# A change to a kernel

A Trainium2 kernel in Tile. Each change is traced through the code before it is run; then its result is given, and at the end why.

## The inputs

From the reference program:

~~~python
D_MODEL = 1024
BATCH = 1
SEQ = 256
DEPTH = 2
D_MIX = D_MODEL
GLA_HEADS = 4
GLA_DK = 64
GLA_DV = 128
GLA_QK = GLA_HEADS * GLA_DK
GLA_WIDTH = GLA_HEADS * GLA_DV
GLA_LOWRANK = 16
GLA_TAU = 16.0
GLA_CHUNK = 64
SSD_HEADS = 8
SSD_HEADDIM = 64
SSD_WIDTH = SSD_HEADS * SSD_HEADDIM
SSD_GROUPS = 2
SSD_STATE = 64
SSD_BC = SSD_GROUPS * SSD_STATE
SSD_CONV = 4
SSD_CONV_DIM = SSD_WIDTH + 2 * SSD_BC
SSD_CHUNK = 128
D_FF = 3584
N_EXPERTS = 8
TOP_K = 2
EPS = 1e-6
IN_SIZES = (GLA_QK, GLA_QK, GLA_WIDTH, GLA_WIDTH, GLA_LOWRANK,
            SSD_WIDTH, SSD_WIDTH, SSD_BC, SSD_BC, SSD_HEADS)
IN_SPLITS = [int(s) for s in np.cumsum(IN_SIZES)[:-1]]
D_IN_PROJ = int(sum(IN_SIZES))
kernel_name = "hybrid_gla_ssd_adaln_moe_trunk"
~~~

The reference program's inputs, by name, type and shape:

~~~text
x: float32 [1, 256, 1024]
c: float32 [1, 1024]
ada_w: float32 [2, 1024, 6144]
ada_b: float32 [2, 6144]
norm1_w: float32 [2, 1024]
w_in: float32 [2, 1024, 2840]
gla_a_w: float32 [2, 16, 256]
gla_a_b: float32 [2, 256]
gla_norm_w: float32 [2, 128]
conv_w: float32 [2, 4, 768]
conv_b: float32 [2, 768]
dt_bias: float32 [2, 8]
a_log: float32 [2, 8]
d_skip: float32 [2, 8]
ssd_norm_w: float32 [2, 512]
w_out: float32 [2, 1024, 1024]
norm2_w: float32 [2, 1024]
ffn_w_gate: float32 [1, 1024, 3584]
ffn_w_up: float32 [1, 1024, 3584]
ffn_w_down: float32 [1, 3584, 1024]
router_w: float32 [1, 1024, 8]
moe_w_gate: float32 [1, 8, 1024, 3584]
moe_w_up: float32 [1, 8, 1024, 3584]
moe_w_down: float32 [1, 8, 3584, 1024]
final_norm_w: float32 [1024]
~~~

## The kernel

This version passes the check below. Parts that the changes do not touch are left out, as marked.

~~~python
from collections import deque
from contextlib import ExitStack
import concourse.bass as bass
import concourse.tile as tile
from concourse import mybir
from concourse._compat import with_exitstack
F = mybir.dt.float32
R = mybir.dt.float32r
BF = mybir.dt.bfloat16
I32 = mybir.dt.int32
U32 = mybir.dt.uint32
AF = mybir.ActivationFunctionType
OP = mybir.AluOpType
AX = mybir.AxisListType
P = 128
# ... lines 16 to 18 left out
FF = 3584
FC = 512
NFC = FF // FC
NE = 8
# ... lines 23 to 29 left out
HALF = P // 2
# ... lines 31 to 43 left out
def trunk(ctx: ExitStack, tc: tile.TileContext, a: dict, out: bass.AP):
    nc = tc.nc
    pe, dve, act, pool, sp = nc.tensor, nc.vector, nc.scalar, nc.gpsimd, nc.sync
    const = ctx.enter_context(tc.tile_pool(name="const", bufs=1))
    wpool = ctx.enter_context(tc.tile_pool(name="wpool", bufs=NH))
    main = ctx.enter_context(tc.tile_pool(name="main", bufs=1))
# ... lines 50 to 52 left out
    def nm(s):
        uid[0] += 1
        return f"{s}_{uid[0]}"
    def ps_mm():
        return psum.tile([P, 512], F, name=nm("mm"), tag="mm", bufs=3)
    def ps_t():
        return psum.tile([P, 512], F, name=nm("pt"), tag="t", bufs=1)
# ... lines 60 to 71 left out
    debts, slots, inuse = deque(), deque(f"s{i}" for i in range(NH)), deque()
# ... lines 73 to 85 left out
        held = {taken[i] for i in raws}
# ... lines 87 to 97 left out
    def free_order(tags):
# ... lines 99 to 101 left out
        return sorted(tags, key=lambda g: last[g])
    def pump():
        n = len(raws)
        while n < len(extra) and state["dma"] < len(plan):
            i = state["dma"]
            kind, what, shape = plan[i]
            state["dma"] += 1
            if kind == "bar":
                continue
            if kind == "ada":
                l, j, k = what
                view = a["ada_w"][l, k * 256:(k + 1) * 256, j * D:(j + 1) * D].rearrange("(k p) n -> p k n", p=P)
            elif kind == "adah":
# ... lines 115 to 123 left out
            if i > 9 and late:
                late.popleft()()
# ... lines 126 to 131 left out
    def split_half(r, shape, i):
        n = shape[0] // 2
        src = r[:, i * n:(i + 1) * n]
# ... lines 135 to 143 left out
        act.activation(h, src, AF.Copy)
        dve.tensor_tensor(lo, src, h.bitcast(F), op=OP.subtract)
        return i * n, n, h, lo
    def split_whole(r, shape):
        n = shape[0] // 2
        (g0, h), (g1, lo) = slot(shape), slot(shape)
        act.activation(h, r, AF.Copy)
# ... lines 151 to 172 left out
    def fill(limit=99):
        while limit and (slots or state["spare"]) and state["next"] < len(plan):
            i = state["next"]
            kind, what, shape = plan[i]
            if kind == "bar":
# ... lines 178 to 181 left out
            if kind == "w":
# ... lines 183 to 201 left out
            elif kind == "ada" and state["debt"]:
# ... lines 203 to 205 left out
            elif kind == "ada":
# ... lines 207 to 214 left out
            n -= 1
            put_off.popleft()()
            put_off.popleft()()
    def pass_bar(limit=99):
        assert plan[state["next"]][0] == "bar"
        state["next"] += 1
        pump()
        fill(limit)
    def w_next():
        if state["lazy"] and not state["hold"]:
            fill()
        return ready.popleft()
    def w_done(more=True):
        slots.extend(inuse.popleft())
        if later:
            finalize()
        tick()
        if more and not state["lazy"] and not state["hold"]:
            fill()
    first = main.tile([P, 512], F, name="first", tag="rt", bufs=2)
    prow, brow, c_rows, jp = first[:102, 0:P], first[:96, P:256], first[:DK, 256:384], first[:, 384:512].bitcast(I32)
    sp.dma_start(c_rows, a["c"].rearrange("b (k p) -> (b k) p", p=P))
    x = main.tile([P, 2, D], F, name="x")
    pool.iota(jp, pattern=[[1, P]], base=0, channel_multiplier=-1)
    ident = const.tile([P, P], F, name="ident")
    dve.tensor_scalar(ident, jp, 0.0, None, op0=OP.is_equal)
    mhalf = const.tile([P, 8], F, name="mhalf")
    pool.memset(mhalf, -0.5)
    euler = const.tile([P, 2], F, name="euler")
    pool.memset(euler, 2.718281828459045)
    ones = const.tile([P, 1], F, name="ones")
    pool.memset(ones, 1.0)
    dtb = const.tile([P, 3, NL, 8], F, name="dtb")
    gaw = const.tile([P, NL, 256], F, name="gaw", tag="gaw")[:25]
    pool.memset(gaw, 0.0)
    rw = const.tile([P, DK, NE], F, name="rw")
    sw = const.tile([P, NL, DK, 24], F, name="sw", tag="sw")
    def load_x():
        for t in range(2):
            sp.dma_start(x[:, t, :], a["x"][0, t * P:(t + 1) * P, :])
    def small_loads():
        act.dma_start(brow, a["ada_b"].rearrange("l (s p) -> (l s) p", p=P))
        r0 = 0
        for name, n in (("norm1_w", 16), ("norm2_w", 16), ("gla_norm_w", 2), ("ssd_norm_w", 8), ("conv_b", 12)):
            act.dma_start(prow[r0:r0 + n, :], a[name].rearrange("l (k p) -> (l k) p", p=P))
            r0 += n
        act.dma_start(prow[r0:r0 + 48, :], a["conv_w"].rearrange("l w (k p) -> (l w k) p", p=P))
    small_loads()
    late = deque()
    def load_late(dst, src):
        late.append(lambda: sp.dma_start(dst, src))
    def load_sw(l):
        load_late(sw[:, l, :, 0:16], a["w_in"][l, :, 1536:1552].rearrange("(k p) n -> p k n", p=P))
        load_late(sw[:, l, :, 16:24], a["w_in"][l, :, 2832:2840].rearrange("(k p) n -> p k n", p=P))
    load_sw(0)
    for i, name in enumerate(("dt_bias", "a_log", "d_skip")):
        load_late(dtb[:, i], dram(a[name], 0, [[0, P], [8, NL], [1, 8]]))
    load_late(gaw[0:16], a["gla_a_w"].rearrange("l r d -> r l d"))
    load_late(gaw[24:25], a["gla_a_b"].rearrange("l (o d) -> o l d", o=1))
    load_sw(1)
    load_late(rw, a["router_w"][0].rearrange("(k p) e -> p k e", p=P))
    s_col = const.tile([P, DK], F, name="s_col")
    negA = const.tile([P, NL, 8], F, name="negA")
    pcol = const.tile([P, 102], F, name="pcol")
    bcol = const.tile([P, 2, 6, DK], F, name="bcol")
    mods = const.tile([P, NL, 6, DK], F, name="mods")
    msum = const.tile([P, NL, 6, DK], F, name="msum")
# ... lines 282 to 290 stand in the diff
    def pc(base, l, per, k):
        i = base + l * per + k
        return pcol[:, i:i + 1]
    def make_cols():
        p = ps_mm()
        pe.transpose(p[:, :102], prow, ident[:102, :102])
        pe.transpose(p[:, 128:224], brow, ident[:96, :96])
        act.activation(pcol, p[:, :102], AF.Copy)
        act.activation(bcol.rearrange("p l j k -> p (l j k)"), p[:, 128:224], AF.Copy)
    wide = {}
    accs = big("ada", [2, 2, 512])
    n_acc = [0]
    def ada_acc():
        n_acc[0] ^= 1
        return accs[:, n_acc[0]]
    def mult_add(acc, w, k):
        if k == 0:
            dve.tensor_scalar(acc, w, s_col[:, k:k + 1], None, op0=OP.mult)
        else:
            dve.scalar_tensor_tensor(acc, w, s_col[:, k:k + 1], acc, op0=OP.mult, op1=OP.add)
    def finalize():
        what = later.popleft()
        if what:
            ada_cols(*what)
            if what[2]:
                sums.popleft()
    def finalize_one():
        while later and not later[0]:
            later.popleft()
        if later:
            finalize()
    def ada_cols(l, j, hf):
        ks = slice(4 * hf, 4 * hf + 4)
        p = ps_t()
        for k in range(4):
            pe.transpose(p[:, k * P:(k + 1) * P], wide[l, j][:, hf, k * P:(k + 1) * P], ident)
        junk = main.tile([P, 512], F, name=nm("rt"), tag="rt", bufs=2)
        for k in range(4):
            act.activation(junk[:, k * P:(k + 1) * P], p[:, k * P:(k + 1) * P], AF.Copy,
                           accum_out=msum[:, l, j, 4 * hf + k:4 * hf + k + 1])
        dve.tensor_tensor(mods[:, l, j, ks], msum[:, l, j, ks], bcol[:, l, j, ks], op=OP.add)
    def ada_half_sum(l, j, hf, i, r):
        if (l, j) not in wide:
            wide[l, j] = ada_acc()
        for kk in range(4):
            mult_add(wide[l, j][:, hf], r[:, kk], 4 * i + kk)
    def ada_half_colsum(l, j, hf, p):
        for k in range(4):
            pe.matmul(p[:, k:k + 1], wide[l, j][:, hf, k * P:(k + 1) * P], ones, start=True, stop=True)
    def ada_half_cols(l, hf, p, mid=lambda: None):
        ks = slice(4 * hf, 4 * hf + 4)
        ada_half_colsum(l, 0, hf, p[:, 0:4])
        mid()
        dve.tensor_tensor(mods[:, l, 0:2, ks], p[:, 0:8].rearrange("p (j k) -> p j k", j=2), bcol[:, l, 0:2, ks],
                          op=OP.add)
    def ada_sum(l, j, i, r, kks=(0, 1)):
        if i == 0 and kks[0] == 0:
            ada_need(l, j - 2)
            wide[l, j] = ada_acc()
        acc = wide[l, j].rearrange("p h n -> p (h n)")
        for kk in kks:
            mult_add(acc, r[:, kk], 2 * i + kk)
        if i == 3 and kks[-1] == 1:
            sums.append(6 * l + j)
            later.extend([None] * 4 + [(l, j, 0), (l, j, 1)])
    def ada_need(l, j):
        while debts and 6 * debts[0][0][0] + debts[0][0][1] <= 6 * l + j:
# ... lines 358 to 360 left out
    def mm3(ps, xh, xl, wh, wl, start, stop):
        pe.matmul(ps, xh, wh, start=start, stop=False)
        pe.matmul(ps, xl, wh, start=False, stop=False)
        pe.matmul(ps, xh, wl, start=False, stop=stop)
    def new_row():
        return main.tile([P, D], F, name=nm("row"), tag="row", bufs=1)
    def row_half(row, col, hf, p):
# ... lines 368 to 370 left out
        act.activation(row[:, hf * 512:(hf + 1) * 512], p, AF.Copy)
    def row_bcast(col):
        row = new_row()
        for hf in range(2):
            row_half(row, col, hf, ps_mm())
# ... lines 376 to 401 left out
    def scaled(eng, tmp, src, scale, shift):
        for k in range(len(scale)):
            if eng is act and shift is None:
                act.activation(tmp[:, k], src[:, k], AF.Copy, scale=scale[k])
            elif eng is act:
                act.activation(tmp[:, k], src[:, k], AF.Identity, scale=scale[k], bias=shift[k])
            elif shift is None:
                dve.tensor_scalar(tmp[:, k], src[:, k], scale[k], None, op0=OP.mult)
            else:
                dve.tensor_scalar(tmp[:, k], src[:, k], scale[k], shift[k], op0=OP.mult, op1=OP.add)
    def split_tmp(src, scale):
        return main.tile([P, len(scale), src.shape[-1]], F, name=nm("sct"), tag="rt", bufs=2)
    def split_cols(dst_h, dst_l, src, scale, shift=None, eng=dve):
        tmp = split_tmp(src, scale)
        scaled(act, tmp, src, scale, shift)
        (dve.tensor_copy if eng is dve else lambda o, i: act.activation(o, i, AF.Copy))(dst_h, tmp)
        dve.tensor_tensor(dst_l, tmp, dst_h.bitcast(F), op=OP.subtract)
    def split_pair(a0, a1, mid=None):
# ... lines 420 to 424 left out
        for i in range(2):
            act.activation((a0, a1)[i][0], tmps[i], AF.Copy)
# ... lines 427 to 430 left out
        h = main.tile([P, DK, 256], R, name=nm("hTh"), tag="hTh")
# ... lines 432 to 439 left out
    def transpose4(src, hf, p):
        for k in range(4):
            kk = 4 * hf + k
            pe.transpose(p[:, k * P:(k + 1) * P], src[:, kk * P:(kk + 1) * P], ident)
# ... lines 444 to 454 left out
    def down_part(ys, t, xT, part, first, last, hfs=(0, 1)):
        k, wh, wl = part
        for hf in hfs:
            hs = slice(hf * 512, (hf + 1) * 512)
            mm3(ys[t][hf], xT[0][:, k, halves_of(t)], xT[1][:, k, halves_of(t)], wh[:, 0, hs], wl[:, 0, hs],
# ... lines 460 to 467 left out
    def handoff(ys, row, xT, k0s, norm, t0_work):
# ... lines 469 to 475 left out
        for hf in range(2):
            for i, part in enumerate(parts):
                down_part(ys, 0, xT, part, False, i == 3, (hf,))
            finalize_one()
            residual(ys[0], row, 0, hf)
# ... lines 481 to 483 left out
        for i, part in enumerate(parts):
            down_part(ys, 1, xT, part, False, i == 3, (0,))
# ... lines 486 to 491 left out
        residual(ys[1], row, 1, 0)
        for i, part in enumerate(parts):
            down_part(ys, 1, xT, part, False, i == 3, (1,))
# ... lines 495 to 498 left out
            if i == 1:
                pv = [norm_T(0, 0, dg0, ps_t()), norm_T(0, 1, dg0, ps_mm())]
        hT = new_hT()
        norm_split(pv, hT, 0, ams, sh)
        residual(ys[1], row, 1, 1)
# ... lines 504 to 514 left out
    am = const.tile([P, DK], F, name="am")
    rwa = const.tile([P, DK, NE], F, name="rwa")
    cst = const.tile([P, NE], F, name="cst")
    def router_consts():
        dve.scalar_tensor_tensor(am, mods[:, 1, 4], 1.0, pcol[:, 24:32], op0=OP.add, op1=OP.mult)
        dve.tensor_tensor(rwa, rw, am[:, :, None].to_broadcast([P, DK, NE]), op=OP.mult)
        p = ps_t()
# ... lines 522 to 526 left out
    def tok_part(ps, hT, t, part, base=0):
        k0, n, wh, wl = part
        for k in range(n):
            kk = base + k0 + k
            mm3(ps, hT[0][:, kk, halves_of(t)], hT[1][:, kk, halves_of(t)], wh[:, k], wl[:, k], kk == 0, kk == 7)
    def quarters(pss):
        return [p[:, h * 256:(h + 1) * 256] for p in pss for h in range(2)]
    def col_part(pss, hT, part, base=0, shared=False):
        k0, n, wh, wl = part
        for ct, ps in enumerate(pss):
            cs = slice(ct * P, (ct + 1) * P)
            for k in range(n):
                kk = base + k0 + k
                mm3(ps, wh[:, k, cs], wl[:, k, cs], hT[0][:, kk], hT[1][:, kk],
                    kk == 0 and not (shared and ct % 2), kk == 7 and not (shared and ct % 2 == 0))
    def first_t0(pss, held):
        def go(hT, mid):
            pss.extend([ps_mm(), ps_mm()])
# ... lines 545 to 561 left out
    def zeroed(mp):
# ... lines 563 to 569 left out
        pool.tensor_copy(alrT[0:1, 0:1], btri[0:1, 0:1])
# ... lines 571 to 577 left out
    def mixer(l, mp, zs, hT, pz, held):
        swh = mp.tile([P, DK, 24], R, name=nm("swh"), tag="swh")
        swl = mp.tile([P, DK, 24], R, name=nm("swl"), tag="swl")
        def small_split():
            act.activation(swh, sw[:, l], AF.Copy)
# ... lines 583 to 598 left out
        def x_done():
            for j in range(2):
                act.activation(xin[:, 2 * j:2 * j + 2, 3:259], px[j].rearrange("p (c t) -> p c t", c=2), AF.Copy)
        px, pq = None, []
        if l == 0:
# ... lines 604 to 611 left out
            def norm_half(i, pv):
                am = norm_cols(0, 0, 1, i)
                args = []
                for j in range(2):
                    k0 = 4 * i + 2 * j
                    args.append((hT[0][:, k0:k0 + 2], hT[1][:, k0:k0 + 2], pv[j],
# ... lines 618 to 621 left out
                split_pair(*args)
# ... lines 623 to 631 left out
            pc_ = ps_t()
# ... lines 633 to 635 left out
            pz.extend([ps_mm(), ps_mm()])
# ... lines 637 to 643 left out
            pc_ = ps_t()
            ada_half_colsum(0, 1, 1, pc_[:, 4:8])
            shared_part(pq, 0)
            pv = [norm_x(1, 0, ps_mm())]
            ada_half_cols(0, 1, pc_)
            pv.append(norm_x(1, 1, ps_t()))
# ... lines 650 to 658 left out
        psw = ps_t()
# ... lines 660 to 662 left out
        for t in range(2):
            act.activation(sz[:, t], pz[t], AF.Silu)
# ... lines 665 to 667 left out
        def delta():
            p = ps_t()
# ... lines 670 to 688 left out
        act.activation(xin[:, 4:6, 3:259], pbc.rearrange("p (c t) -> p c t", c=2), AF.Copy)
# ... lines 690 to 698 left out
        act.activation(xc[:, 0:4], xc[:, 0:4], AF.Silu)
        act.activation(xc[:, 4:6], xc[:, 4:6], AF.Silu)
# ... lines 701 to 703 left out
        pl = ps_t()
# ... lines 705 to 719 left out
        for j in range(2):
            act.activation(qkT[:, 2 * j:2 * j + 2].rearrange("p c t -> p (c t)"), pq[j], AF.Copy)
# ... lines 722 to 725 left out
        def x_tok(t, p):
            for ct in range(4):
                pe.transpose(p[:, ct * P:(ct + 1) * P], xc[:, ct, halves_of(t)], ident)
            act.activation(xtok[:, t], p, AF.Copy)
# ... lines 730 to 732 left out
        def v_part(ps, base):
            part = w_next()
            for t in range(2):
                tok_part(ps[t], hT, t, part, base)
            w_done()
        ees = []
        def decay(t, pcb):
            pcb = [q.rearrange("p (h i) -> p h i", h=4) for q in pcb]
            for h in range(8):
                pe.matmul(pcb[h // 4][:, h % 4], dta[:, t, h:h + 1].to_broadcast([P, P]), tri, start=True, stop=True)
            if t == 0:
                both = big("q4", [2, 8, P])
                ees.extend((both[:, 0], both[:, 1]))
# ... lines 746 to 754 left out
        def masked(t):
            gm = mp.tile([P, 2, P], F, name=nm("gm"), tag="gm", bufs=1)
            dve.tensor_tensor(gm, pGv[:, t], tri[:, None, :].to_broadcast([P, 2, P]), op=OP.mult)
# ... lines 758 to 761 left out
        pv = [ps_mm(), ps_mm()]
# ... lines 763 to 769 left out
        pb = ps_mm()
        pbv = pb.rearrange("p (d t) -> p d t", d=2)
        for dt_ in range(2):
            for t in range(2):
                pe.matmul(pbv[:, dt_, halves_of(t)], la[:, t, halves_of(dt_)], btri, start=True, stop=True)
        pcum = ps_t()
        pe.matmul(pcum[:, :16], tri, dta.rearrange("p t h -> p (t h)"), start=True, stop=True)
        x_tok(1, xp[1])
        blast = mp.tile([P, 2, 4], F, name=nm("bl"), tag="bl")
        act.activation(blast, pbv[:, :, 63::64], AF.Copy)
        cum = mp.tile([P, 2, 8], F, name=nm("cum"), tag="cum")
        act.activation(cum, pcum[:, :16].rearrange("p (t h) -> p t h", t=2), AF.Copy)
# ... lines 782 to 817 left out
        pG = ps_mm()
# ... lines 819 to 824 left out
        for t in range(2):
            act.activation(v[:, t], pv[t], AF.Copy)
        point(l, 4)
        pg = [ps_mm(), ps_mm()]
        mg = big("xm", [2, D])
        def contrib(c, p):
# ... lines 831 to 833 left out
            for dt_ in range(2):
                for b in range(2):
                    ps_ = slice(b * 64, (b + 1) * 64)
                    src = p[ps_, dt_ * 256 + b * P:dt_ * 256 + (b + 1) * P]
                    dst = s_pad[c][ps_, 2 * dt_ + b, :]
                    if c == 0:
                        dve.tensor_copy(dst, src)
                    else:
                        dve.scalar_tensor_tensor(dst, s_pad[c - 1][ps_, 2 * dt_ + b, :],
                                                 eb[ps_, dt_, c * 64 + 63:c * 64 + 64], src,
# ... lines 844 to 881 left out
        p = ps_t()
# ... lines 883 to 886 left out
        for c in range(3):
            o = (c % 2) * 64
            act.activation(ktt[o:o + 64, c, :], p[o:o + 64, (c // 2) * 256:(c // 2 + 1) * 256], AF.Copy)
# ... lines 890 to 892 left out
        p = ps_t()
# ... lines 894 to 903 left out
        pst = ps_t()
        pe.matmul(pst, btok, xdl, start=True, stop=True)
        for g in range(2):
            ps_ = slice(g * 64, (g + 1) * 64)
            act.activation(s_ssd[ps_, g * 256:(g + 1) * 256], pst[ps_, g * 256:(g + 1) * 256], AF.Copy)
# ... lines 909 to 916 left out
        pyi = ps_mm()
# ... lines 918 to 930 left out
        for t in range(2):
            act.activation(sg[:, t], pg[t], AF.Silu)
        point(l, 5)
        mT = new_hT()
        def merged_T(t, k0):
            ts_ = halves_of(t)
            cols = [pc(34, l, 4, k) if k0 else pc(32, l, 1, 0) for k in range(4)]
            split_cols(mT[0][:, k0:k0 + 4, ts_], mT[1][:, k0:k0 + 4, ts_], transpose4(mg[:, t], k0 // 4, ps_mm()),
# ... lines 939 to 946 left out
        py = [ps_pair(), ps_pair()]
# ... lines 948 to 958 left out
    def down(ys, c, ths, mid=None):
        for i in range(4):
            k, n, wh, wl = w_next()
            for t in range(len(ys)):
                down_part(ys, t, ths, (2 * (i // 2) + k, wh, wl), c == 0 and i == 0, False)
# ... lines 964 to 968 left out
    def new_th(fp, width, bufs=1):
        th = fp.tile([P, 4, width], R, name=nm("fth"), tag="fth", bufs=bufs)
        tl = fp.tile([P, 4, width], R, name=nm("ftl"), tag="ftl", bufs=bufs)
        return th, tl
    def halves_tiles():
        return (main.tile([P, 512], R, name=nm("yh"), tag="rt", bufs=2),
                main.tile([P, 640], R, name=nm("yl"), tag="xn", bufs=2)[:, :512])
    def transp(h, ths, t, ps=ps_t):
        pv = transpose4(h, 0, ps())
        act.activation(ths[0][:, :, halves_of(t)], pv, AF.Copy)
        dve.tensor_tensor(ths[1][:, :, halves_of(t)], pv, ths[0][:, :, halves_of(t)].bitcast(F), op=OP.subtract)
    def tok_product(hT, nt):
        pss = [ps_mm() for _ in range(nt)]
# ... lines 982 to 987 left out
    def silu(fp, pss):
        s = fp.tile([P, len(pss), FC], F, name=nm("fsg"), tag="fsg", bufs=2)
        for i, p in enumerate(pss):
            act.activation(s[:, i], p, AF.Silu)
        fill()
        return s
    def gated(s, pss):
        for i, p in enumerate(pss):
            dve.tensor_tensor(s[:, i], p, s[:, i], op=OP.mult)
        fill()
    def dense(fp, hT, ys, first, at):
        def col_product():
            pss = [ps_mm(), ps_mm()]
            for i in range(4):
                col_part(quarters(pss), hT, w_next(), 4 * (i // 2), shared=True)
                w_done(i < 3)
            return pss
        pg, held = first
        first_rest(pg, held, hT)
        s0 = silu(fp, pg)
        gated(s0, tok_product(hT, 2))
        ths = None
        for c in range(1, NFC):
            s = silu(fp, col_product())
            at(c)
            if c == 1:
                ths = new_th(fp, 256, 2)
                for t in range(2):
                    transp(s0[:, t], ths, t, (ps_t, ps_mm)[t])
            gated(s, col_product())
            nxt = new_th(fp, 256, 2)
            sv = s.rearrange("p i (k t) -> p (i k) t", k=2)
            act.activation(nxt[0], sv, AF.Copy)
            dve.tensor_tensor(nxt[1], sv, nxt[0].bitcast(F), op=OP.subtract)
            down(ys, c - 1, ths)
            ths = nxt
        return ths
    def modal(narrow, body):
        if narrow is None:
            body(False)
        else:
            with tc.If(narrow == 1) as cmp:
                body(True)
            with cmp.Else():
                body(False)
    def mm_slots(dsts, nar):
        for ps, xs, wh, _, start, _ in dsts:
            if nar:
                pe.matmul(ps, xs[:, 0:HALF].rearrange("p s two -> p (s two)"), wh, start=start, stop=False)
            else:
                pe.matmul(ps, xs[:, :, 0], wh, start=start, stop=False)
                pe.matmul(ps, xs[:, :, 1], wh, start=False, stop=False)
        for ps, xs, _, wl, _, stop in dsts:
            both = xs[:, 0:HALF].rearrange("p s two -> p (s two)")
            pe.matmul(ps, both if nar else xs[:, :, 0], wl, start=False, stop=stop)
    def whole(more=True):
        parts = [w_next(), w_next()]
        def done():
            w_done(False)
            w_done(more)
        return parts, done
    def moe_order(experts):
        prev = None
        for e in experts:
            for c in range(NFC):
                for kind in "GU":
                    for i in range(2):
                        yield kind, e, c, i
                if prev:
                    for i in range(2):
                        yield ("D",) + prev + (i,)
                prev = (e, c)
# ... lines 1060 to 1073 stand in the diff
                if nar:
                    pe.matmul(p[:, ks], src[:, ks], fold, start=True, stop=True)
                else:
                    pe.transpose(p[:, ks], src[:, ks], ident)
            return p
        def blocks(t, nar):
# ... lines 1080 to 1109 stand in the diff
                ops[e] = operand(e)
            X, narrow, _ = ops[e]
            if kind in "GU" and not i:
                ps[(kind,) + key] = ps_mm()
            if (kind, c, i) == ("D", 0, 0):
                ys[e] = ps_pair()
            parts, done = whole()
            dsts = []
            for k0, m, wh, wl in parts:
                for k in range(m):
                    if kind in "GU":
                        kk = 4 * i + k0 + k
                        dsts.append((ps[(kind,) + key], X[:, kk], wh[:, k], wl[:, k], kk == 0, kk == 7))
                    elif kind == "L":
                        dsts.append((ys[e][i], th[key][:, k0 + k], wh[:, k], wl[:, k], False, k0 + k == 3))
                    else:
                        kk = 2 * i + k0 + k
                        for hf in range(2):
# ... lines 1128 to 1146 stand in the diff
                at(e, c, "GU".index(kind) * 2 + i, ys)
            elif kind == "D":
                e1, c1 = (e, c + 1) if c + 1 < NFC else (experts[experts.index(e) + 1], 0)
                at(e1, c1, 4 + i, ys)
            else:
                at(e, NFC, i, ys)
        assert not due
        return ys[experts[-1]]
    def glu_items(wg, wu, wd, each=None):
        def down(c):
            for i in range(2):
                f0 = c * FC + i * 256
                w_item(wd[f0:f0 + 256, :].rearrange("(k p) n -> p k n", p=P), [2, D])
                if each:
                    each()
        for c in range(NFC):
            for w in (wg, wu):
                for i in range(2):
                    w_item(w[i * 512:(i + 1) * 512, c * FC:(c + 1) * FC].rearrange("(k p) n -> p k n", p=P), [4, FC])
                    if each:
                        each()
            if c:
                down(c - 1)
        down(NFC - 1)
    def moe_items(experts, index=lambda e: e):
        wg, wu, wd = a["moe_w_gate"][0], a["moe_w_up"][0], a["moe_w_down"][0]
        def item(kind, e, c, i):
            f0 = c * FC
            if kind in "GU":
                w, r, n = wg if kind == "G" else wu, slice(i * 512, (i + 1) * 512), slice(f0, f0 + FC)
            elif kind == "D":
                w, r, n = wd, slice(f0 + i * 256, f0 + (i + 1) * 256), slice(0, D)
            else:
                w, r, n = wd, slice(f0, f0 + FC), slice(i * 512, (i + 1) * 512)
            def view():
                return w[bass.ds(index(e), 1), r, n].rearrange("o (k p) n -> p (o k) n", p=P)
            w_item(view, [2, D] if kind == "D" else [4, FC])
        for t in moe_order(experts):
            item(*t)
    def moe(mo, ys, row, mT):
        l = 1
        for tag in MOE_TAGS + MOE_SLOTS:
            pools[tag] = mo
        lg = mo.tile([P, 2, 8], F, name="lg")
        mx = mo.tile([P, 2, 8], F, name="mx")
        ix = mo.tile([P, 2, 8], U32, name="ix")
        ixf = mo.tile([P, 2, 8], F, name="ixf")
        oh = mo.tile([P, 2, 2, 8], F, name="oh")
        pr = mo.tile([P, 2, 2], F, name="pr")
        mr = mo.tile([P, 2, 8], F, name="mr")
        mb = mo.tile([P, 2, 8], BF, name="mb")
        gates = mo.tile([P, 2, 8], F, name="gates")
        pos = mo.tile([P, 2, 8], F, name="pos")
        cnt = mo.tile([P, 8], F, name="cnt")
        cmx = mo.tile([P, 1], F, name="cmx")
        cmi = mo.tile([P, 1], I32, name="cmi")
        shc = mods[:, l, 3]
        strib = mo.tile([P, P], BF, name="strib")
        pool.tensor_tensor(strib, tri, ident, op=OP.subtract)
        onesb = mo.tile([P, P], BF, name="onesb")
# ... lines 1207 to 1215 stand in the diff
        dve.scalar_tensor_tensor(fold, fold, 1.0, pm2[:, 0], op0=OP.is_le, op1=OP.mult)
        few = mo.tile([P, NE], I32, name="few")
        turns = mo.tile([P, 4, 2], F, name="turns")
        pool.iota(turns[:, :, 0], pattern=[[1, 4]], base=0, channel_multiplier=0, allow_small_or_imprecise_dtypes=True)
        pool.iota(turns[:, :, 1], pattern=[[-1, 4]], base=7, channel_multiplier=0, allow_small_or_imprecise_dtypes=True)
        key = mo.tile([P, NE], F, name="key")
        pick = mo.tile([P, NE, NE], F, name="pick")
        info = mo.tile([P, 8, NE], F, name="info")
        order = mo.tile([P, 8, NE], F, name="order")
        ids = mo.tile([P, 2, NE], I32, name="ids")
        lend(*MOE_TAGS)
        xT = big("xm", [DK, 256])
        def stat_T(t, hf, p):
            pv = transpose4(x[:, t], hf, p)
            ks = slice(4 * hf, 4 * hf + 4)
            act.activation(xT[:, ks, halves_of(t)], pv, AF.Copy)
        def logits(t, p, hf):
            for kk in range(4 * hf, 4 * hf + 4):
                pe.matmul(p[:, 0:8], xT[:, kk, halves_of(t)], rwa[:, kk], start=kk == 0, stop=kk == 7)
        def choose(t, p, r):
            dve.scalar_tensor_tensor(lg[:, t], p[:, 0:8], r, cst, op0=OP.mult, op1=OP.add)
            dve.max(mx[:, t], lg[:, t])
            dve.max_index(ix[:, t], mx[:, t], lg[:, t])
            dve.tensor_copy(ixf[:, t], ix[:, t])
            dve.tensor_tensor(oh[:, t], iota_s[:, None, :8].to_broadcast([P, 2, 8]),
                              ixf[:, t, 0:2, None].to_broadcast([P, 2, 8]), op=OP.is_equal)
            dve.tensor_tensor(mb[:, t], oh[:, t, 0], oh[:, t, 1], op=OP.add)
        parts = last_parts((0, 2))
        state["hold"] = True
        sq0, fin0, _ = row_stats(0)
        sq1, fin1, _ = row_stats(1)
        for hf in range(2):
            for i, part in enumerate(parts):
                down_part(ys, 0, mT, part, False, i == 3, (hf,))
            residual(ys[0], row, 0, hf)
            sq0(hf)
        r0 = fin0()
        for i, part in enumerate(parts):
            down_part(ys, 1, mT, part, False, i == 3, (0,))
        residual(ys[1], row, 1, 0)
        sq1(0)
        pl = [ps_mm(), ps_mm()]
        for i, part in enumerate(parts):
            down_part(ys, 1, mT, part, False, i == 3, (1,))
            w_done()
            if i == 1:
                stat_T(0, 0, ps_t())
                stat_T(0, 1, ps_mm())
        lend("hTl")
        tp = ps_pair()
        stat_T(1, 0, tp[0])
        for hf in range(2):
            logits(0, pl[0], hf)
        logits(1, pl[1], 0)
        residual(ys[1], row, 1, 1)
        slots.extend(MOE_SLOTS)
        turn_over(*[taken[i] for i in sorted(raws)[:MOE_TURNED]])
        assert state["part"] is None
        state["wide"] = state["apart"] = True
        fill(1)
        stat_T(1, 1, tp[1])
        sq1(1)
        g2 = new_row()
        row_half(g2, mods[:, l, 5], 0, ps_mm())
        choose(0, pl[0], r0)
        logits(1, pl[1], 1)
        row_half(g2, mods[:, l, 5], 1, ps_y(turn[0]))
        r1 = fin1()
        choose(1, pl[1], r1)
        lend("xm")
        pp = ps_mm()
        pe.matmul(pp[:, 0:8], strib, mb[:, 0], start=True, stop=True)
        pe.matmul(pp[:, 8:16], strib, mb[:, 1], start=True, stop=False)
        pe.matmul(pp[:, 8:16], onesb, mb[:, 0], start=False, stop=True)
        pe.matmul(pp[:, 16:24], onesb, mb[:, 0], start=True, stop=False)
        pe.matmul(pp[:, 16:24], onesb, mb[:, 1], start=False, stop=True)
        for t, r in enumerate((r0, r1)):
            dve.tensor_scalar(mr[:, t], mb[:, t], r, None, op0=OP.mult)
        dve.tensor_copy(pos, pp[:, 0:16].rearrange("p (t e) -> p t e", t=2))
        dve.tensor_scalar(few, pp[:, 16:24], float(HALF), None, op0=OP.is_le)
        def second_weights():
            dve.tensor_tensor(pr[:, :, 0], mx[:, :, 1], mx[:, :, 0], op=OP.subtract)
            pool.tensor_tensor(pr[:, :, 1], euler, pr[:, :, 0], op=OP.pow)
        def make_gates():
            dve.tensor_copy(cnt, pp[:, 16:24])
            dve.tensor_reduce(cmx, cnt, axis=AX.X, op=OP.max)
            dve.tensor_scalar(cmi, cmx, float(-P), 0.0, op0=OP.add, op1=OP.max)
            dve.tensor_scalar(pr[:, :, 0:1], pr[:, :, 1:2], 1.0, None, op0=OP.add)
            dve.reciprocal(pr[:, :, 0:1], pr[:, :, 0:1])
            dve.tensor_tensor(pr[:, :, 1:2], pr[:, :, 1:2], pr[:, :, 0:1], op=OP.mult)
            for t in range(2):
                dve.tensor_scalar(gates[:, t], oh[:, t, 0], pr[:, t, 0:1], None, op0=OP.mult)
                dve.scalar_tensor_tensor(gates[:, t], oh[:, t, 1], pr[:, t, 1:2], gates[:, t], op0=OP.mult, op1=OP.add)
        xg = []
        pTs = const.tile([P, 2, 2, P], R, name="pTs", tag="gaw")
        pm_ = const.tile([P, NL * DK * 24], F, name="pm", tag="sw")[:, :2 * P].rearrange("p (t s) -> p t s", t=2)
        def load_fnw():
            w = big("hTh", [2, D])[:, 0]
            pool.dma_start(w, dram(a["final_norm_w"], 0, [[0, P], [1, D]]))
            return w
        arranged = [False]
        def columns(i):
            if arranged[0] and i:
                return [order[:, q:q + 2, i] for q in (0, 2, 4)]
            return [c[:, :, i] for c in (pos, mr, gates)]
        def arrange():
            iota_e = iota_s[:, :NE]
            for t in range(2):
                dve.tensor_copy(info[:, t], pos[:, t])
                dve.tensor_copy(info[:, 2 + t], mr[:, t])
                dve.tensor_copy(info[:, 4 + t], gates[:, t])
            dve.tensor_copy(info[:, 6], cnt)
            dve.tensor_copy(info[:, 7], iota_e)
            dve.scalar_tensor_tensor(key, cnt, float(NE), iota_e, op0=OP.mult, op1=OP.add)
            dve.memset(key[:, 0:1], -1.0)
            dve.tensor_tensor(pick, key[:, None, :].to_broadcast([P, NE, NE]),
                              key[:, :, None].to_broadcast([P, NE, NE]), op=OP.is_lt)
            dve.tensor_reduce(key, pick, axis=AX.X, op=OP.add)
            dve.tensor_tensor(pick, key[:, None, :].to_broadcast([P, NE, NE]),
                              turns.rearrange("p a b -> p (a b)")[:, :, None].to_broadcast([P, NE, NE]), op=OP.is_equal)
            picked = main.tile([P, 512], F, name=nm("rt"), tag="rt", bufs=2).rearrange("p (q i e) -> p q i e", q=8, i=NE)
            dve.tensor_tensor(picked, pick[:, None].to_broadcast([P, 8, NE, NE]),
                              info[:, :, None, :].to_broadcast([P, 8, NE, NE]), op=OP.mult)
            dve.tensor_reduce(order, picked, axis=AX.X, op=OP.add)
            dve.tensor_scalar(ids[:, 0], order[:, 6], float(HALF), None, op0=OP.is_le)
            dve.tensor_copy(ids[:, 1], order[:, 7])
        def slot_map(e, base):
            pm = pm_
            pos, mr = columns(e)[:2]
            if base:
                sl = mo.tile([P, 2], F, name=nm("sl"), tag="sl", bufs=2)
                dve.tensor_scalar(sl, pos, float(-base), None, op0=OP.add)
            for t in range(2):
                dve.tensor_scalar(pm[:, t], iota_s, (sl if base else pos)[:, t:t + 1], mr[:, t:t + 1],
                                  op0=OP.is_equal, op1=OP.mult)
            return pm
        def pairs(e):
            pos, mr = columns(e)[:2]
            for t in range(2):
                dve.tensor_scalar(pm2[:, t], iota_h, pos[:, t:t + 1], mr[:, t:t + 1], op0=OP.is_equal, op1=OP.mult)
        def gather(pm, hf, ps):
            p = ps()
            for k in range(4):
                kk = hf * 4 + k
                for t in range(2):
                    pe.matmul(p[:, k * P:(k + 1) * P], x[:, t, kk * P:(kk + 1) * P], pm[:, t], start=t == 0, stop=t == 1)
            return (p.rearrange("p (k s) -> p k s", k=4), [am[:, 4 * hf + k:4 * hf + k + 1] for k in range(4)],
                    [shc[:, 4 * hf + k:4 * hf + k + 1] for k in range(4)])
        def gathered(e, hf):
            ks = slice(4 * hf, 4 * hf + 4)
            if len(xg) < 2 and e % 2 == len(xg):
                xg.append(big(("hTh", "hTl")[e % 2], [DK, P, 2], R))
            return xg[e % 2][:, ks, :, 0], xg[e % 2][:, ks, :, 1]
        def slots_T(e, pm, ps=ps_t, narrow=None):
            pT = pTs[:, e % 2]
            p = ps()
            def body(nar):
                for t in range(2):
                    pe.transpose(p[:, t * P:(t + 1) * P], (pm2 if nar else pm)[:, t], ident)
            modal(narrow, body)
            act.activation(pT, p[:, :256].rearrange("p (t s) -> p t s", t=2), AF.Sign)
            return pT
        def y_split(y, hf, row=None):
            src = y[hf]
            if row is not None:
                src = mo.tile([P, 512], F, name=nm("ys"), tag="gs")
                dve.tensor_tensor(src, y[hf], row[:, hf * 512:(hf + 1) * 512], op=OP.mult)
            yh, yl = halves_tiles()
            act.activation(yh, src, AF.Copy)
            dve.tensor_tensor(yl, src, yh.bitcast(F), op=OP.subtract)
            return yh, yl
        def combine(e, pT, yhl, hf, first, dst, ps=ps_mm):
            hs = slice(hf * 512, (hf + 1) * 512)
            for t in range(2):
                p = ps()
# ... lines 1391 to 1400 left out
        def finisher(fnw):
# ... lines 1402 to 1409 left out
            def write():
# ... lines 1411 to 1418 left out
                for t in range(2):
                    if t:
                        act.activation(xf[:, t], xf[:, t], AF.Copy, scale=rs[t])
# ... lines 1422 to 1428 left out
        split_pair(*[gathered(0, hf) + gather(pm, hf, ps) for hf, ps in enumerate((ps_t, ps_mm))])
# ... lines 1430 to 1436 left out
        narrow = {0: is_narrow(0)}
# ... lines 1438 to 1441 left out
        def split_slots(e, hf):
            dst, (src, scale, shift) = gathered(e, hf), gather(m["pm"], hf, free)
            def body(nar):
                w = HALF if nar else P
                split_cols(*[d[:, :, :w] for d in dst], src[:, :, :w], scale, shift, act)
            modal(narrow[e][1], body)
        def at(e, c, t, ys):
            nonlocal acc, fnw
            where = (c, t)
            if e == 0:
# ... lines 1452 to 1457 left out
                if where == (2, 3):
                    pT[0] = slots_T(0, pm, free, narrow[0][0])
# ... lines 1460 to 1468 left out
            else:
                if where == (0, 5):
                    m["y"][0] = y_split(ys[e - 1], 0)
                if where == (1, 0):
                    m["y"][1] = y_split(ys[e - 1], 1)
# ... lines 1474 to 1479 left out
            if e < NE - 1:
                if where == (3, 1):
                    narrow[e + 1] = is_narrow(e + 1)
# ... lines 1483 to 1486 left out
                if where == (4, 3):
                    pT[e + 1] = slots_T(e + 1, m["pm"], free, narrow[e + 1][0])
# ... lines 1489 to 1498 left out
            elif where == (NFC, 0):
                m["y"][0] = y_split(ys[e], 0, g2)
        acc = fnw = None
        y = run_experts(mo, list(range(NE)), lambda e: (xg[e % 2],) + narrow[e], fold, at)
        extra.remove("xm")
        sq, write = finisher(fnw)
        y1 = mo.tile([P, 512], F, name=nm("ys"), tag="us")
# ... lines 1506 to 1512 left out
        with tc.If(over > 0):
            xg.clear()
            arranged[0] = False
            for e in range(NE):
                pm = slot_map(e, P)
                for hf in range(2):
                    split_cols(*gathered(e, hf), *gather(pm, hf, ps_mm))
# ... lines 1520 to 1525 left out
                y = run_experts(mo, [e], lambda e: (xg[e % 2], None, None), fold, lambda *_: None)
# ... lines 1527 to 1587 left out
    with tc.tile_pool(name="mix0", bufs=1) as mp:
# ... lines 1589 to 1600 left out
        py, g1, mT = mixer(0, mp, zs, None, [], [])
    with tc.tile_pool(name="ffn", bufs=1) as fp:
        pools["spare"] = fp
        pss, held = [], []
        hT = handoff(py, g1, mT, (0, 2), (0, 16, 4, 3), first_t0(pss, held))
        ys = [ps_pair(), ps_pair()]
        g2 = [None]
        def at(c):
            if c == NFC - 1:
                g2[0] = row_bcast(mods[:, 0, 5])
        ths = dense(fp, hT, ys, (pss, held), at)
# ... lines 1612 to 1614 left out
        pz, held = [], []
        hT = handoff(ys, g2[0], ths, (0, 2), (1, 0, 1, 0), first_t0(pz, held))
    with tc.tile_pool(name="mix1", bufs=1) as mp:
        py, g1, mT = mixer(1, mp, zeroed(mp)[1](), hT, pz, held)
    with tc.tile_pool(name="moe", bufs=1) as mo:
# ... lines 1620 to 1623 left out
def kernel(**inputs):
# ... lines 1625 to 1629 left out
    for name in _INS:
        v = np.ascontiguousarray(inputs[name])
        arrays["in_" + name] = v
        aps[name] = nc.dram_tensor("in_" + name, v.shape, mybir.dt.from_np(v.dtype), kind="ExternalInput").ap()
    o = nc.dram_tensor("out_0", (1, 256, D), F, kind="ExternalOutput").ap()
# ... lines 1635 to 1638 left out
~~~

## The check

Each version is built for the chip and then run in the instruction-level simulator with its race detector on. The run must end, and the outputs must be finite and agree with the reference within bounds. A version can fail by a data race, a semaphore race, a deadlock, NaN or inf, wrong values, a read of memory that it has not written, or a refusal by the build. The simulator fills memory that was never written with NaN and refuses most reads of bytes that still belong to an earlier tile. Tile gives a tile its slot at its first write; tiles of one tag take their slots in the order in which the code first writes them, while other ready work may be reordered; a deadlock over slots is found when the kernel is built. The race detector takes semaphore waits and drains, with what follows from them, as order. Queue order serves between TensorE's matmuls and transposes, except in the row-tile case below; on another engine it does not order a compute instruction's write after an earlier compute instruction's read, whatever the distance. It also counts as data races, when nothing orders them, two engines on one PSUM bank and 32-partition quadrant, reads included; two matmuls from different row tiles of one tiling mode into one bank and quadrant; and two Pool instructions in which different Q7 cores both read or both write the same 16 partitions, the cores being counted from each operand's start partition. A wait on an engine's compute instruction covers its earlier compute instructions. Most reads of SBUF or PSUM bytes last written under another tensor's name are refused, padding included.

## Change 1, to the kernel above

~~~diff
--- before.py
+++ after.py
@@ -282,9 +282,9 @@
     pt = ps_t()
     pe.transpose(pt[:, :DK], c_rows, ident[:DK, :DK])
     act.activation(s_col, pt[:, :DK], AF.Silu)
-    tri = const.tile([P, P], F, name="tri")
+    tri = const.tile([P, P], F, name="tri", tag="tri")
     dve.tensor_scalar(tri, jp, 0.0, None, op0=OP.is_ge)
-    btri = const.tile([P, P], F, name="btri")
+    btri = const.tile([P, P], F, name="btri", tag="btri")
     dve.tensor_scalar(btri, jp, 0.0, 1.0 / 16.0, op0=OP.is_ge, op1=OP.mult)
     dve.memset(btri[0:64, 64:128], 0.0)
     bmask = btri.bitcast(I32)
@@ -1060,14 +1060,12 @@
         for i in range(2):
             yield ("L",) + prev + (i,)
     def run_experts(mo, experts, operand, fold, at):
-        gs, us, sil, th, ys, ops = {}, {}, {}, {}, {}, {}
+        gs, gw, us, sil, hid, th, ys, ops = {}, {}, {}, {}, {}, {}, {}, {}
         due, ps = {}, {}
         order = list(moe_order(experts))
         where = {t: n for n, t in enumerate(order)}
-        def copied(tag, p):
-            out = mo.tile([P, FC], F, name=nm(tag), tag=tag)
-            act.activation(out, p, AF.Copy)
-            return out
+        def rows(tag):
+            return mo.tile([P, FC], F, name=nm(tag), tag=tag)
         def folded(src, nar, p):
             for k in range(4):
                 ks = slice(k * P, (k + 1) * P)
@@ -1080,30 +1078,41 @@
             return t.rearrange("p (k t) -> p k t", k=4)[:, :, :HALF if nar else P]
         def put(n, f, *args):
             due.setdefault(n, []).append((f, args))
-        def copy(kind, key):
-            (gs if kind == "G" else us)[key] = copied("gs" if kind == "G" else "us", ps.pop((kind,) + key))
-        def gate(key):
-            src, p = gs.pop(key), ps_t()
-            s = sil[key] = mo.tile([P, FC], F, name=nm("fsg"), tag="fsg")
+        def gate_rows(key):
+            p = ps.pop(("G",) + key)
+            g, w = gs[key], gw[key] = rows("gs"), rows("gw")
+            return lambda nar: act.activation(g if nar else w, p, AF.Copy if nar else AF.Silu)
+        def up_rows(key):
+            p, t = ps.pop(("U",) + key), rows("us")
+            us[key] = t
+            src, q = gs.pop(key), ps_t()
+            s = sil[key] = mo.tile([P, 4, HALF], F, name=nm("fsg"), tag="fsg")
             def body(nar):
-                folded(src, nar, p)
-                act.activation(blocks(s, nar), blocks(p, nar), AF.Silu)
-            modal(ops[key[0]][2], body)
+                act.activation(t, p, AF.Copy)
+                if nar:
+                    folded(src, nar, q)
+                    act.activation(s, blocks(q, nar), AF.Silu)
+            return body
         def hidden(key):
-            src, p, s = us.pop(key), ps_mm(), sil[key]
+            src, s, w = us.pop(key), sil[key], gw[key]
+            p = hid[key] = ps_mm()
             def body(nar):
-                folded(src, nar, p)
-                sv = blocks(s, nar)
-                dve.tensor_tensor(sv, blocks(p, nar), sv, op=OP.mult)
-            modal(ops[key[0]][2], body)
+                if nar:
+                    folded(src, nar, p)
+                    dve.tensor_tensor(s, blocks(p, nar), s, op=OP.mult)
+                else:
+                    dve.tensor_tensor(w, w, src, op=OP.mult)
+            return body
         def parted(key):
             t = th[key] = mo.tile([P, 4, P, 2], R, name=nm("fth"), tag="fth", bufs=2)
-            s = sil.pop(key)
+            s, p, w = sil.pop(key), hid.pop(key), gw.pop(key)
             def body(nar):
-                sv, tv = blocks(s, nar), t[:, :, :HALF if nar else P]
+                if not nar:
+                    folded(w, nar, p)
+                sv, tv = s if nar else blocks(p, nar), t[:, :, :HALF if nar else P]
                 act.activation(tv[:, :, :, 0], sv, AF.Copy)
                 dve.tensor_tensor(tv[:, :, :, 1], sv, tv[:, :, :, 0].bitcast(F), op=OP.subtract)
-            modal(ops[key[0]][2], body)
+            return body
         for n, (kind, e, c, i) in enumerate(order):
             key = (e, c)
             if (kind, c, i) == ("G", 0, 0):
@@ -1128,19 +1137,27 @@
                             hs = slice(hf * 512, (hf + 1) * 512)
                             dsts.append((ys[e][hf], th[key][:, kk], wh[:, k, hs], wl[:, k, hs], c == 0 and kk == 0,
                                          c == NFC - 1 and kk == 3))
-            modal(narrow, lambda nar: mm_slots(dsts, nar))
             late = key >= LATE_SPLITS
-            if not late:
-                done()
             if kind in "GU" and i:
-                put(n, copy, kind, key)
+                put(n, gate_rows if kind == "G" else up_rows, key)
             if (kind, i) == ("U", 1):
                 lag = 1 if key == (experts[-1], NFC - 1) else 2
-                put(n, gate, key)
                 put(n + lag, hidden, key)
                 put(n + lag + 1, parted, key)
-            for f, args in due.pop(n, ()):
-                f(*args)
+            steps = due.pop(n, ())
+            here = [f(*args) for f, args in steps if late and args[0][0] == e]
+            if here:
+                def both(nar):
+                    mm_slots(dsts, nar)
+                    for f in here:
+                        f(nar)
+                modal(ops[e][2], both)
+            else:
+                modal(narrow, lambda nar: mm_slots(dsts, nar))
+                if not late:
+                    done()
+                for f, args in steps:
+                    modal(ops[args[0][0]][2], f(*args))
             if late:
                 done()
             if kind in "GU":
@@ -1207,9 +1224,9 @@
         pool.memset(onesb, 1.0)
         iota_s = mo.tile([P, P], F, name="iota_s")
         pool.iota(iota_s, pattern=[[1, P]], base=0, channel_multiplier=0, allow_small_or_imprecise_dtypes=True)
-        iota_h = mo.tile([P, P], F, name="iota_h")
+        iota_h = const.tile([P, P], F, name="iota_h", tag="btri")
         pool.iota(iota_h, pattern=[[1, HALF], [0, 2]], base=0, channel_multiplier=0, allow_small_or_imprecise_dtypes=True)
-        fold = mo.tile([P, P], F, name="fold")
+        fold = const.tile([P, P], F, name="fold", tag="tri")
         pool.iota(fold, pattern=[[-2, P]], base=0, channel_multiplier=1, allow_small_or_imprecise_dtypes=True)
         pm2 = mo.tile([P, 2, P], F, name="pm2")
         dve.tensor_scalar(pm2[:, 0], fold, 0.0, None, op0=OP.is_ge)
~~~

### Trace

1. Inventory, in the order of the diff.
- `tri` and `btri` in `const` (bufs=1) receive explicit tags.
- `run_experts` gains the dicts `gw` and `hid`. `copied` becomes `rows`, which only makes a [P, 512] fp32 tile in `mo`.
- `copy` and `gate` become `gate_rows` (tags gs and gw) and `up_rows` (us, PSUM tag t, fsg now [P, 4, 64]).
- `hidden` keeps its PSUM tile of tag mm in `hid`. `parted` now transposes in the wide case. All four return a body.
- In the item loop, the steps of a late key of the same expert join the weight product in one `modal`; other steps get a modal each.
- `iota_h` moves to `const` tag btri and `fold` to `const` tag tri.

2. Do the borrowed tags lose live data? `strib` is formed by `pool.tensor_tensor(strib, tri, ident, op=OP.subtract)`, which stands before the iota into `fold`. Printed readers of `tri` (`masked`, `decay`, `pcum`) and of `btri` (`pbv`, `alrT`) belong to the mixers, earlier in code order. Each new tile's first write therefore waits for the old tile's last reader. `fold` and `iota_h` are wholly written by their iotas under their own names before `pm2[:, 0]` or `pairs` reads them. All sizes are [P, 128] fp32. No printed line of `moe` after the iotas names `tri` or `btri`; left-out lines cannot be judged.

3. Space in `mo`: `iota_h` and `fold` leave (2 x 512 B), fsg falls from 2048 to 1024 B, and gw adds 2048 B. The sum is -1024 - 1024 + 2048 = 0, and `const` does not grow.

4. Assignment: `g, w = gs[key], gw[key] = rows("gs"), rows("gw")` gives the pair to both targets, so `g` is `gs[key]` and `w` is `gw[key]`. The narrow branch writes `g` with Copy; the wide one writes `w` with Silu. Reads match: `folded(src, nar, q)` reads `gs` only when narrow, and `dve.tensor_tensor(w, w, src, op=OP.mult)` reads gw only when wide. With `narrow` None only `body(False)` runs, and neither `g` nor `s` is written or read. No unwritten bytes are read.

5. Values. In the wide case silu(G) * U is formed in rows and then transposed by `folded(w, nar, p)`; an elementwise product commutes with a plain transpose. In the narrow case `fold` adds the two rows of a pair, so Silu must follow it, and it does in `up_rows`. Shapes: `blocks(q, True)` is [P, 4, 64], like `s`; `blocks(p, False)` is [P, 4, 128], like `tv[:, :, :, 0]`. Engines are legal: ScalarE reads PSUM, VectorE takes one PSUM input in the narrow product and two SBUF inputs on the same partitions in the wide one.

6. Can the `if here` branch drop a step of another expert? A drop needs steps of two experts at one item. `parted` of (e-1, 6) falls on G0 of (e, 0), which has no step of its own. `hidden` of (e, 0) falls on D1 of (e-1, 6), alone as well. Both go through the else arm with `ops[args[0][0]][2]`. Nothing is dropped, and `assert not due` holds. In the final expert, lag 1 puts `hidden` on D0 and `parted` on D1 before the L items.

7. PSUM tag mm, 3 buffers. `hid` now lives from `hidden` to `parted`. Middle trip: `hidden` at D1, then G0 of the next chunk writes its own bank, then `parted` frees the first; two are live. First trip: G(0,1) and hid at item 5, U(0,1) and hid at item 6; two again. Left-out lines of `at` may take the third. Printed lines show no shortage.

8. Tag gw, one buffer: `mo` has bufs=1 and `rows` passes no bufs. The life of `w` runs from `gate_rows` (G1) to `folded(w, ...)` in `parted`. Middle trip, items counted from G0: G1 is 1, U1 is 3, D0 and D1 are 4 and 5, and the next G0 is 6. `parted` falls at 3 + 2 + 1 = 6 and the next `gate_rows` at 7. That order holds.

9. First trip: at (0, 0) `prev` is None, so no D items follow. The order is G0=0, G1=1, U0=2, U1=3, then (0, 1) G0=4, G1=5, U0=6, U1=7, D0=8. `put(n + lag, hidden, key)` gives item 5 and `put(n + lag + 1, parted, key)` gives item 6. `gate_rows` of (0, 1) is also put at item 5, behind `hidden`. So the second gw tile's first write, in the wide branch at item 5, precedes in the code the last read of the first gw tile at item 6.

10. Did the earlier tags meet this? gs was emptied by `gate` at item 3, us by `hidden` at item 5 before its next write at item 7, and fsg by `parted` at item 6 before its write at item 7. Only gw crosses. Its slot is released when `parted` of (0, 0) has read it, and that is a modal block behind the one that wants the slot.

11. Can scheduling rescue it? `parted` of (0, 0) depends on `hidden`, not on `gate_rows` of (0, 1), so as loose instructions its transposes on TensorE, the last read of `w`, could run ahead. Here both stand in `tc.If`/`Else` units, and an instruction cannot leave its unit. A whole later If would have to be scheduled before an earlier one that contains the unmet write. If the units keep code order, the item 5 block waits for a release that only the item 6 block produces: a cycle over the slot, found at the build. Even if (0, 1) is late, the item 5 unit still precedes the item 6 unit. The value of LATE_SPLITS is left out but does not alter this. Whether such units may pass one another is left open here.

12. The overflow loop calls `run_experts(mo, [e], ...)` with `narrow` None; every such run repeats the crossing as loose instructions in one outer If, where TensorE running ahead of ScalarE could settle it.

13. Weighing: values, spaces, operands and borrowed tags close on printed lines. The one fault is the gw slot on a run's first chunk, where the next write stands before the last read with one buffer. The forecast is a deadlock over that slot at build time; the remaining doubt is whether the scheduler advances the later If unit.

Verdict before the run: it deadlocks (chance of passing: 30 in 100).

### Result

The version deadlocked.

~~~text
DeadlockException: Deadlock detected!
Tile hTh_2234_16351 (needed by I-16352, InstDMACopy from kernel.py::1331) is waiting for a slot of tag 'hTh' of pool 'main' (bufs=1); all of that tag's slots are held by hTh_666_5119.
Tile gw_704_5376 (needed by I-5377, BassTileConditionalBlock from kernel.py::1029) is waiting for a slot of tag 'gw' of pool 'moe' (bufs=1); all of that tag's slots are held by gw_685_5242.
Tile xm_712_5453 (needed by I-5454, InstDMACopy from kernel.py::126) is waiting for a slot of tag 'xm' of pool 'main' (bufs=1); all of that tag's slots are held by xm_673_5157.
If the tiles on a line above must be live at the same time, raise bufs= for their tag or give some of them another tag.
  line 1652, in kernel: with tile.TileContext(nc) as tc:
~~~

## Trying a fix

Steps 9 to 11 found it: gw_704_5376 is the second chunk's tile, gw_685_5242 the first's, and I-5377 the `modal` unit at item 5. The hTh and xm lines likely follow. The first chunk's `parted` must precede `gate_rows` of the second chunk at item 5; moving it avoids another 2048 B buffer.

~~~diff
--- before.py
+++ after.py
@@ -1142,7 +1142,8 @@
                 put(n, gate_rows if kind == "G" else up_rows, key)
             if (kind, i) == ("U", 1):
-                lag = 1 if key == (experts[-1], NFC - 1) else 2
+                head = key == (experts[0], 0)
+                lag = 1 if head or key == (experts[-1], NFC - 1) else 2
                 put(n + lag, hidden, key)
-                put(n + lag + 1, parted, key)
+                put(n + lag + (0 if head else 1), parted, key)
             steps = due.pop(n, ())
             here = [f(*args) for f, args in steps if late and args[0][0] == e]
~~~

On each run's first chunk `hidden` and then `parted` fall on item 4, a unit before `gate_rows` of the next chunk at item 5, even when late steps share a unit. Overflow runs gain the same order. Space is unchanged; tag mm needs G(0,1) and hid together at item 4, two of three. The remaining risk is a left-out mm user in `at`, or a later fault hidden by the deadlock. Chance of passing: 77 in 100.

The patched version passed the check.

The pass bears out the slot order as the fault; the patch, which was not run on a chip, cures it for the check. `hidden` moves one item earlier and `parted` two, so on each run's first chunk no weight product stands between them. The change's other parts stay. The overflow runs take the same lines, but the result does not test them alone. No other printed tag crosses.

## Why change 1 failed

When the last read of a one-slot tag's tile and the next tile's first write stand in separate `modal` blocks, placing the read first in the code avoids this cycle; the other order can deadlock, as here. That comes from the code, from the rule that a tile's slot is given at its first write, and from the build's deadlock report. Before the change the gated values, already transposed, lived in `fsg`, whose next write came after `parted` on the first trip too.

On a chip. The build stops while the instructions are being ordered, so no program exists and nothing reaches a chip.

The trace in hindsight. The forecast was right, and for the right cause. Steps 8 and 9 decided it; recounting the first and middle trips gives the same items, and the space sum of 0 B in step 3 holds.

Step 11 left open whether a later If unit may be moved ahead; the result shows that this did not rescue the build. The step missed that, if (0, 1) is late, `hidden` of (0, 0) shares the item 5 unit with `gate_rows` of (0, 1); `parted` then depends on that unit, and no reordering of units could help. As the value of `LATE_SPLITS` is left out, the result does not settle whether independent units may pass one another. Step 12, the overflow loop, is not tested separately by either run; its calls have the same first chunk, and `experts[0]` in the patched version covers them too. Steps 2 and 7 rested partly on left-out lines, as they said. The patched version keeps the borrowed tags of step 2 and passes with them.

To carry over. When a pipelined loop gains a single-buffer tile that lives across steps in separate If blocks, lay out the first trip, where the filler items are missing, and check that the tile's last read stands before the next tile's first write.
